# A change to a kernel

A Trainium2 kernel in Tile. Each change is traced through the code before it is run; then its result is given, and at the end why.

## The inputs

From the reference program:

~~~python
D_MODEL = 1024
BATCH = 1
SEQ = 512
DEPTH = 2
N_A_LAYERS = DEPTH // 2
N_B_LAYERS = DEPTH - N_A_LAYERS
A_HEADS = 8
A_HEAD_DIM = 128
A_WIDTH = A_HEADS * A_HEAD_DIM
A_CONV = 4
A_CHUNK = 64
B_HEADS = 16
B_GROUPS = 2
B_HPG = B_HEADS // B_GROUPS
B_HEAD_DIM = 64
B_WIDTH = B_HEADS * B_HEAD_DIM
N_BRANCH = 3
L_CMP = 32
CMP_STRIDE = 16
CMP_HIDDEN = 256
L_SLC = 64
N_SEL = 16
WINDOW = 512
Q_BLOCK = 64
NUM_BUCKETS = 32
MAX_DISTANCE = 128
EPS = 1e-6
NEG_INF = -1e30
SEL_BOOST = 1e9
kernel_name = "yoco_deltanet_nsa_hybrid"
_drawn_inputs = setup_inputs
def setup_inputs(seed: int = 0) -> dict:
    key = jax.random.key(seed)
    ks = jax.random.split(key, 24)
    f32 = jnp.float32
    def nrm(k, shape, scale):
        return jax.random.normal(k, shape, f32) * scale
    a_cols = 4 * A_WIDTH + 2 * A_HEADS
    b_cols = 4 * B_WIDTH + N_BRANCH * B_HEADS
    dt = jnp.exp(jax.random.uniform(ks[9], (N_A_LAYERS, A_HEADS), f32, math.log(1e-3), math.log(1e-1)))
    return {
        "x": nrm(ks[0], (BATCH, SEQ, D_MODEL), 1.0),
        "c": nrm(ks[1], (BATCH, D_MODEL), 1.0),
        "rel_bias": nrm(ks[2], (NUM_BUCKETS, B_HEADS), 0.3),
        "ada_w": nrm(ks[3], (DEPTH, D_MODEL, 3 * D_MODEL), 0.5 * D_MODEL ** -0.5),
        "ada_b": nrm(ks[4], (DEPTH, 3 * D_MODEL), 0.02),
        "norm_g": 1.0 + nrm(ks[5], (DEPTH, D_MODEL), 0.02),
        "a_in_w": nrm(ks[6], (N_A_LAYERS, D_MODEL, a_cols), D_MODEL ** -0.5),
        "a_conv_w": nrm(ks[7], (N_A_LAYERS, A_CONV, 3 * A_WIDTH), A_CONV ** -0.5),
        "a_A_log": jnp.log(jax.random.uniform(ks[8], (N_A_LAYERS, A_HEADS), f32, 1.0, 16.0)),
        "a_dt_bias": dt + jnp.log(-jnp.expm1(-dt)),
        "a_onorm_g": 1.0 + nrm(ks[10], (N_A_LAYERS, A_HEAD_DIM), 0.02),
        "a_out_w": nrm(ks[11], (N_A_LAYERS, A_WIDTH, D_MODEL), A_WIDTH ** -0.5),
        "kv_norm_g": 1.0 + nrm(ks[12], (D_MODEL,), 0.02),
        "kv_w": nrm(ks[13], (D_MODEL, 6 * B_GROUPS * B_HEAD_DIM), D_MODEL ** -0.5),
        "cmp_pos_k": nrm(ks[14], (L_CMP, B_HEAD_DIM), 0.1),
        "cmp_pos_v": nrm(ks[15], (L_CMP, B_HEAD_DIM), 0.1),
        "cmp_k_w1": nrm(ks[16], (L_CMP * B_HEAD_DIM, CMP_HIDDEN), (L_CMP * B_HEAD_DIM) ** -0.5),
        "cmp_k_w2": nrm(ks[17], (CMP_HIDDEN, B_HEAD_DIM), CMP_HIDDEN ** -0.5),
        "cmp_v_w1": nrm(ks[18], (L_CMP * B_HEAD_DIM, CMP_HIDDEN), (L_CMP * B_HEAD_DIM) ** -0.5),
        "cmp_v_w2": nrm(ks[19], (CMP_HIDDEN, B_HEAD_DIM), CMP_HIDDEN ** -0.5),
        "b_in_w": nrm(ks[20], (N_B_LAYERS, D_MODEL, b_cols), D_MODEL ** -0.5),
        "b_out_w": nrm(ks[21], (N_B_LAYERS, B_WIDTH, D_MODEL), B_WIDTH ** -0.5),
        "final_g": 1.0 + nrm(ks[22], (D_MODEL,), 0.02),
    }
def setup_inputs(seed=0):
    import zlib
    import numpy as np
    out = dict(_drawn_inputs(seed))
    spreads = {}
    factors = {'rel_bias': 6.507,
     'ada_b': 3.477,
     'norm_g': 7.825,
     'a_onorm_g': 8.0,
     'kv_norm_g': 8.0,
     'cmp_pos_k': 8.0,
     'cmp_pos_v': 8.0,
     'cmp_k_w1': 5.271,
     'cmp_k_w2': 5.335,
     'final_g': 2.826}
    for name, (base, spread) in spreads.items():
        noise = np.random.default_rng([zlib.crc32(name.encode()), seed]).standard_normal(out[name].shape)
        drawn = base * np.exp(spread * noise) if base else spread * noise
        out[name] = __import__('jax').numpy.asarray(drawn.astype(out[name].dtype))
    for name, factor in factors.items():
        out[name] = (out[name] * factor).astype(out[name].dtype)
    return out
~~~

## The kernel

This version passes the check below. Parts that the changes do not touch are left out, as marked.

~~~python
from contextlib import ExitStack
from functools import partial
import numpy as np
import concourse.bass as bass
import concourse.tile as tile
from concourse import mybir
from concourse._compat import with_exitstack
F32 = mybir.dt.float32
F32R = mybir.dt.float32r
BF = mybir.dt.bfloat16
AF = mybir.ActivationFunctionType
ALU = mybir.AluOpType
AX = mybir.AxisListType
P = 128
T = 512
KT = 8
EPS = 1e-6
CST = {}
def _consts():
    parts = []
    def add(name, a):
        a = np.asarray(a, np.float32).reshape(P, -1)
        off = sum(x.shape[1] for x in parts)
        parts.append(a)
# ... lines 25 to 35 left out
def V(ap, off, dims):
    return bass.AP(tensor=ap.tensor, offset=ap.offset + off, ap=[list(ap.ap[0])] + [list(d) for d in dims])
def bc(ap, n):
    return ap.unsqueeze(len(ap.shape)).to_broadcast(list(ap.shape) + [n])
@with_exitstack
def tile_hybrid_trunk(ctx: ExitStack, tc: tile.TileContext, A, out, dbg=None):
    nc = tc.nc
    dbg = dbg or {}
    def pool(name, bufs, space=None):
        kw = {} if space is None else {"space": space}
        return ctx.enter_context(tc.tile_pool(name=name, bufs=bufs, **kw))
    cp = pool("const", 1)
    big = pool("big", 1)
    wp = pool("wp", 2)
    tp = pool("tmp", 11)
    pd = pool("psd", 2, bass.MemoryType.PSUM)
    pm = pool("psm", 3, bass.MemoryType.PSUM)
    dr = pool("scr", 1, bass.MemoryType.DRAM)
    def dump(name, ap):
        if name in dbg:
            nc.sync.dma_start(dbg[name], ap)
# ... lines 57 to 60 left out
    def tt(eng, o, a, b, op):
        eng.tensor_tensor(out=o, in0=a, in1=b, op=op)
    def act(o, i, fn=AF.Copy, **kw):
        nc.scalar.activation(o, i, fn, **kw)
    def tmp(name, shape=(P, T), dt=F32):
        return tp.tile(list(shape), dt, name=name, tag="t")
# ... lines 67 to 70 left out
    def arena(tag, name, dt=F32):
        return big.tile([P, 4096], dt, name=name, tag=tag)
    def by8(t):
        return t.rearrange("p (k t) -> p k t", k=8)
    def by84(t):
        return t.rearrange("p (h n f) -> p h n f", h=8, n=4)
    ident = cp.tile([P, P], F32, name="ident")
    ones = cp.tile([P, P], F32, name="ones")
    colp = cp.tile([P, A["cols"].shape[1]], F32, name="colp")
    rows = cp.tile([P, 16], F32, name="rows")
    pos = cp.tile([P, 2, 16], F32, name="pos")
    w2 = cp.tile([P, 2, 2, 64], F32, name="w2")
    rbt = cp.tile([33, 16], F32, name="rbt")
    nc.sync.dma_start(colp, A["cols"])
    nc.vector.memset(ones, 1.0)
    class Shared:
        def __init__(self, name):
            self.t, self.o = cp.tile([P, 1920], F32, name=name, tag="phase"), 0
# ... lines 89 to 107 left out
    epst = cp.tile([P, 1], F32, name="epst")
    nc.vector.memset(epst, EPS)
    arenas = {t: arena(t, "ar" + t) for t in "AKNYX"}
    V_ = big.tile([P, 4096], F32, name="arV", tag="V")
    arenas["V"] = V_
    def load_w(src):
        raw = wp.tile([P, KT, P], F32, name="wraw", bufs=3)
        nc.sync.dma_start(raw, src)
        return raw
    def split_w(raw, on_pool=4, parts=None, split=False, src=None):
        hi, lo = parts or (wp.tile([P, KT, P], F32R, name=n, bufs=3) for n in ("whi", "wlo"))
        if src is not None:
            act(hi, raw)
            act(lo, hi.bitcast(F32), scale=-1.0)
            nc.gpsimd.dma_start(lo, src, accum_op=ALU.add)
            return hi, lo
        q = 2 if split else KT
        act(hi[:, :q], raw[:, :q])
        if split:
            nc.vector.tensor_copy(hi[:, q:], raw[:, q:])
        h = KT - on_pool
        if split:
            tt(nc.vector, lo[:, :2], raw[:, :2], hi[:, :2].bitcast(F32), ALU.subtract)
            tt(nc.vector, lo[:, 2:h], raw[:, 2:h], hi[:, 2:h].bitcast(F32), ALU.subtract)
        elif h:
            tt(nc.vector, lo[:, :h], raw[:, :h], hi[:, :h].bitcast(F32), ALU.subtract)
        if h < KT:
            tt(nc.gpsimd, lo[:, h:], raw[:, h:], hi[:, h:].bitcast(F32), ALU.subtract)
        return hi, lo
    def dense_steps(src, xh, xl, name, on_pool=4, raw=None, parts=None, tag="d", done=None, ahead=True, adds=False):
        raw = raw if raw is not None else load_w(src)
        if ahead:
            yield None
        wh, wl = split_w(raw, on_pool, parts, src=src if adds else None)
        if ahead:
            yield None
        ps = (pd if tag == "d" else pm).tile([P, T], F32, name=name, tag=tag)
        for k in range(KT):
            nc.tensor.matmul(ps, wh[:, k], xh[:, k], start=(k == 0), stop=False)
            yield ps
            nc.tensor.matmul(ps, wl[:, k], xh[:, k], start=False, stop=False)
            yield ps
            nc.tensor.matmul(ps, wh[:, k], xl[:, k], start=False, stop=(k == KT - 1))
            if k == KT - 1 and done:
                done(ps)
            yield ps
    def gate_steps(src, xh, xl, name, done):
        raw = load_w(src)
        yield None
        w = wp.tile([P, KT, P], F32R, name="whi", bufs=3)
        act(w[:, :, 0:64], raw[:, :, 0:64])
        tt(nc.vector, w[:, :, 64:128], raw[:, :, 0:64], w[:, :, 0:64].bitcast(F32), ALU.subtract)
        yield None
        ps = pd.tile([P, T], F32, name=name, tag="d")
        for k in range(KT):
            for x in (xh, xl):
                nc.tensor.matmul(ps, w[:, k], x[:, k], start=(k == 0 and x is xh), stop=(k == KT - 1 and x is xl))
                if k == KT - 1 and x is xl:
                    done(ps)
                yield ps
    def dense(*a, **kw):
        for ps in dense_steps(*a, ahead=False, **kw):
            pass
        return ps
    todo, later, clock = [], [], [0]
    def after(n, f):
        later.append((clock[0] + n, f))
# ... lines 175 to 183 left out
    chain = []
    class Ahead:
        def __init__(self, steps, early=False):
            self.steps, self.n, self.stage, self.i, self.early = steps, 0, 0, len(chain), early
            chain.append(self)
        def go(self, stage):
            while self.stage < stage:
                next(self.steps)
                self.stage += 1
        def __iter__(self):
            return self
        def __next__(self):
            self.go(2)
            self.n += 1
            near, far = (chain[self.i + i] if self.i + i < len(chain) else None for i in (1, 2))
            if self.n == 2 and near:
                near.go(2)
            if self.n == 4 and far:
                far.go(2 if far.early else 1)
            if self.n == 6 and self.i + 3 < len(chain):
                if chain[self.i + 3].early:
                    chain[self.i + 3].go(1)
            return next(self.steps)
    def fill(n):
        while n > 0 and todo:
            if next(todo[0], None) is None:
                todo.pop(0)
# ... lines 211 to 213 left out
    def residual(wsrc, h_, l_, gate, xin, xout, name, after, tags="dddddddd"):
        sums = []
        def done(j, ps):
# ... lines 217 to 221 left out
            else:
                sums.append(sq)
            after(j)
        return [dense_steps(wsrc[j], h_, l_, f"{name}{j}", tag=tags[j], done=partial(done, j)) for j in range(3, KT)], sums, done
    nsmall = [0]
    def rsqrt(dst, src, scale):
        nsmall[0] += 1
        shape = list(src.shape)
        x = tp.tile(shape, F32, name=f"nx{nsmall[0]}", tag="nx", bufs=2)
        w = tp.tile(shape, F32, name=f"nw{nsmall[0]}", tag="nw", bufs=2)
        ts(nc.vector, x, src, scale, EPS)
# ... lines 233 to 235 left out
        for _ in range(3):
            stt(w, dst, -0.5, dst, ALU.mult, ALU.mult)
            tt(nc.vector, w, w, x, ALU.mult)
            stt(dst, w, 1.5, dst, ALU.add, ALU.mult)
    mod = cp.tile([P, 2, 24], F32, name="mod")
    csil = cp.tile([P, 8], F32, name="csil")
    act(csil, c_col, AF.Exp, scale=-1.0)
    nc.vector.tensor_scalar_add(csil, csil, 1.0)
    nc.vector.reciprocal(csil, csil)
    tt(nc.vector, csil, csil, c_col, ALU.mult)
    scb = cp.tile([P, KT, 32], F32, name="scb", tag="scb")
    nc.vector.tensor_copy(scb, bc(csil, 32))
    part, due, loaded = [None], [], []
    pieces = iter(range(32))
    def ada_end():
        while loaded:
            loaded.pop(0)()
        while due:
            due.pop(0)()
    def ada_piece(space=None):
        i = next(pieces)
        while due:
            due.pop(0)()
        q, k = i // 4, i % 4 * 2
        l, q = ((0, 4), (0, 5), (1, 2), (1, 3), (1, 0), (1, 1), (1, 4), (1, 5))[q]
        if space is None:
            w = wp.tile([P, 2, T], F32, name=f"aw{i}", tag="wraw", bufs=3)
        else:
            w = space[:, i % 2 * 1024:][:, :1024].rearrange("p (a f) -> p a f", a=2)
        nc.sync.dma_start(w, A["ada_w"][l, q][:, k:k + 2])
        def add():
            if k == 0:
                part[0] = tp.tile([P, T], F32, name=f"ap{i}", tag="ap", bufs=1) if space is None else space[:, 2048:][:, :T]
            for e in range(2):
                c = csil[:, k + e:k + e + 1]
                if k + e == 0:
                    act(part[0], w[:, e], scale=c)
                else:
                    stt(part[0], w[:, e], c, part[0], ALU.mult, ALU.add)
            if k == 6:
                due.append(partial(finish, part[0]))
        def finish(part):
            ps = bank(f"as{i}")
            for j in range(4):
                nc.tensor.transpose(ps[:, j], part[:, j * P:(j + 1) * P], ident)
            m = mod[:, l, 4 * q:4 * q + 4]
            nc.vector.tensor_reduce(out=m, in_=ps, axis=AX.X, op=ALU.add)
            tt(nc.vector, m, m, adab[:, l, 4 * q:4 * q + 4], ALU.add)
        while loaded:
            loaded.pop(0)()
        loaded.append(add)
    xT = by8(arenas["A"])
    xsrc = A["xT"].rearrange("(k p) t -> p k t", p=P)
    spaces = [arena(t, f"as{t}") for t in ("xh", "xl")]
    wk = [arenas[t].rearrange("p (k c) -> p k c", k=KT) for t in "XV"]
    chunks = [spaces[k // 4][:, k % 4 * 1024:][:, :1024].rearrange("p (k f) -> p k f", k=KT) for k in range(KT)]
    for k in range(KT):
        nc.sync.dma_start(chunks[k], A["ada_s"][k])
        if k == 0:
# ... lines 295 to 300 stand in the diff
        act(r, r, AF.Exp, scale=-0.5)
        return r
    gs = cp.tile([P, 2, KT], F32, name="gs")
    kT = by8(arenas["K"])
    xh, xl = by8(arena("N", "xsh", F32R)), by8(arena("Y", "xsl", F32R))
    open_ps = [(pd if i < 2 else pm).tile([P, T], F32, name=f"pc{i}", tag="d" if i < 2 else "s") for i in range(4)]
    acc = tmp("rs0acc")
    order = lambda *e: tc.manual_schedule(engines={getattr(mybir.EngineType, n) for n in e})
    ordered = ExitStack()
    ordered.enter_context(order("PE"))
    adab1 = cp.tile([P, 8], F32, name="adab1")
    nc.vector.tensor_scalar_add(adab1, adab[:, 0, 8:16], 1.0)
    def square(k):
        sq = acc if k == 0 else tmp(f"rs0sq{k}")
        act(sq, xT[:, k], AF.Square)
        if k:
            tt(nc.vector, acc, acc, sq, ALU.add)
    sums0 = {}
    def gain_sums(k):
        with tc.high_priority(offset=200):
            ps = pm.tile([P, P], F32, name=f"gain{k}", tag="m")
            for i in range(KT):
                g = i % 4
                nc.tensor.matmul(ps[32 * g:32 * g + 32], scb[:, i], chunks[k][:, i], start=(i < 4), stop=(i >= 4), tile_position=(0, 32 * g))
            sums0[k] = tmp(f"gainp{k}", (P, P))
            act(sums0[k], ps)
    def gain(k):
        with tc.high_priority(offset=200):
            ps = pm.tile([P, P], F32, name=f"gainc{k}", tag="m")
            nc.tensor.transpose(ps, sums0[k], ident)
            g = gs[:, 0, k:k + 1]
            nc.vector.tensor_reduce(out=g, in_=V(ps, 0, [[32, 4]]), axis=AX.X, op=ALU.add)
            nc.vector.tensor_scalar(out=g, in0=g, scalar1=adab1[:, k:k + 1], scalar2=normg[:, 0, k:k + 1], op0=ALU.add, op1=ALU.mult)
            act(xh[:, k], xT[:, k], scale=g)
            stt(xl[:, k], xT[:, k], g, xh[:, k].bitcast(F32), ALU.mult, ALU.subtract)
    parts0 = {}
    def key_weights(k):
        if k % 2 == 0:
            parts0[k] = [wp.tile([P, 2, T], F32R, name=n, bufs=3) for n in ("whi", "wlo")]
        hi, lo = (t[:, k % 2] for t in parts0[k - k % 2])
# ... lines 341 to 346 stand in the diff
        hi, lo = key_weights(k)
        if k + 1 < KT:
            gain_sums(k + 1)
        for i, (w, x) in enumerate(((hi, xh), (lo, xh), (hi, xl))):
            for c, ps in enumerate(open_ps):
                nc.tensor.matmul(ps, w[:, c * P:(c + 1) * P], x[:, k], start=(i == 0 and k == 0), stop=(i == 2 and k == KT - 1))
            if i == 0 and k + 1 < KT:
                gain(k + 1)
        for j in ((), (), (0,), (1, 2), (3, 4), (5, 6, 7), (), ())[k]:
            square(j)
        if k == 5:
# ... lines 358 to 369 stand in the diff
        nc.sync.dma_start(t, A[n])
    cw = convw[:, 0:8]
    edge, bsum = cp.tile([P, 8, 3], F32, name="edge"), cp.tile([P, 8], F32, name="bsum")
    tt(nc.vector, edge[:, :, 1], cw[:, :, 0], cw[:, :, 1], ALU.add)
    tt(nc.vector, edge[:, :, 0], edge[:, :, 1], cw[:, :, 2], ALU.add)
    nc.vector.tensor_copy(edge[:, :, 2], cw[:, :, 0])
    tt(nc.vector, bsum, edge[:, :, 0], cw[:, :, 3], ALU.add)
    def taps(ct, dst, src):
        act(dst, src, scale=convw[:, ct, 3:4])
        for k in range(3):
# ... lines 380 to 395 stand in the diff
            ps = pm.tile([P, T], F32, name=f"shift{i}", tag="m")
            for k in range(KT):
                g = k % 4
                nc.tensor.matmul(ps[32 * g:32 * g + 32], scb[:, k], shw[i][:, k], start=(k < 4), stop=(k >= 4), tile_position=(0, 32 * g))
            sums0[i] = tmp(f"shiftp{i}")
            act(sums0[i], ps)
    def shift(i):
        with tc.high_priority(offset=200):
            ps = bank(f"shiftc{i}")
            for j in range(4):
                nc.tensor.transpose(ps[:, j], sums0[i][:, j * P:(j + 1) * P], ident)
            m = mod[:, 0, 4 * i:4 * i + 4]
            nc.vector.tensor_reduce(out=m, in_=V(ps, 0, [[P, 4], [32, 4]]), axis=AX.X, op=ALU.add)
            tt(nc.vector, m, m, adab[:, 0, 4 * i:4 * i + 4], ALU.add)
# ... lines 410 to 438 stand in the diff
        for i in range(4):
            h = 4 * half + i
            ready(16 + h)
            sq.append(tmp(f"sq{src.name}{h}"))
            act(sq[i], src[:, h], AF.Square)
        return sq
    def sumsq_part(sq, ps, half):
        for i in range(4):
            nc.tensor.matmul(ps[32 * i:32 * i + 32], C("sel32").rearrange("p (j c) -> p j c", j=2)[:, half], sq[i],
                             start=(half == 0), stop=(half == 1), tile_position=(0, 32 * i))
    def sumsq_cols(ps, dst, name, between=0, also=()):
        sr = tmp("ssr" + name)
        act(sr, ps)
        for f in also:
            f()
        fill(between)
        ps = bank("sst" + name)
        for n in range(4):
            nc.tensor.transpose(ps[:, n], sr[:, n * P:(n + 1) * P], ident)
        for j in range(2):
            nc.vector.tensor_copy(dst[:, 4 * j:4 * j + 4], V(ps, j, [[32, 4], [P, 4]]))
    def tbl(name):
        return ta(8, 4)
    vN = by84(arenas["V"])
    vT = {}
    silu, silu_at = {}, {}
    def ready(ct):
        while todo and (ct not in silu or clock[0] < silu_at[ct] + 26):
            fill(3)
        settle(silu[ct])
    def conv_steps(ct, dst, on_pool, adds=False, first=False):
        def taps_of(ps):
            act(dst, ps, scale=convw[:, ct, 3:4])
            for k in range(3):
                s = 3 - k
                stt(dst[:, s:], ps[:, :T - s], convw[:, ct, k:k + 1], dst[:, s:], ALU.mult, ALU.add)
        def done(ps):
            if first:
                with tc.high_priority(offset=800):
                    taps_of(ps)
            else:
                taps_of(ps)
# ... lines 481 to 487 stand in the diff
    def with_pieces(steps):
        for i, s in enumerate(steps):
            if i == 13:
                ada_piece()
            yield s
        ada_piece()
    def value(h):
        vT[h] = tmp(f"vT{h}")
        steps = conv_steps(8 + h, vT[h], 8, adds=True, first=h < 3)
        yield from steps if h < 4 else with_pieces(steps)
    def value_rows(h):
        ready(8 + h)
        ps = bank(f"vt{h}")
        for n in range(4):
            nc.tensor.transpose(ps[:, n], vT[h][:, n * P:(n + 1) * P], ident)
        for n in range(4):
            act(vN[:, h, n], ps[:, n], scale=rkb[:, h, n:n + 1])
    zT = by8(arenas["X"])
    zslot = lambda h: (h + 4) % 8
    qT = xT
    def gate_proj(h):
# ... lines 509 to 523 stand in the diff
        yield None
        w0[j] = split_w(raw, src=A["wO"][j])
        yield None
# ... lines 527 to 532 stand in the diff
    psab = pm.tile([P, T], F32, name="psab", tag="m")
    for k in range(KT):
        g = k % 4
        nc.tensor.matmul(psab[32 * g:32 * g + 32], wab[:, k], xT[:, k], start=(k < 4), stop=(k >= 4), tile_position=(0, 32 * g))
    abp = tmp("abp")
    act(abp, psab)
    taps(7, kT[:, 7], kn[7])
    fill(4)
    ps = bank("psab2")
    for n in range(4):
        nc.tensor.transpose(ps[:, n], abp[:, n * P:(n + 1) * P], ident)
    abt = ta(16, 4)
    beta, gg, tx, te, tu = tbl("beta"), tbl("gg"), tbl("tx"), tbl("te"), tbl("tu")
    egc, gcc, erest, egl = tbl("egc"), tbl("gcc"), tbl("erest"), tbl("egl")
    fl = lambda a: a.rearrange("p h n -> p (h n)")
    ksq = by8(arenas["V"])
    def bias_of_keys(i):
        ps = pm.tile([P, T], F32, name=f"bk{i}", tag="m")
        for k in range(KT):
            g = k % 4
            nc.tensor.matmul(ps[32 * g:32 * g + 32], shb[:, k], wk[i][:, k], start=(k < 4), stop=(k >= 4), tile_position=(0, 32 * g))
        part = tmp(f"bkp{i}")
        nc.vector.tensor_copy(part, ps)
        return part
    def keys(i, part):
        h = slice(4 * i, 4 * i + 4)
        ps = bank(f"bkc{i}")
        for j in range(4):
            nc.tensor.transpose(ps[:, j], part[:, j * P:(j + 1) * P], ident)
        nc.vector.tensor_reduce(out=bk[:, h], in_=V(ps, 0, [[P, 4], [32, 4]]), axis=AX.X, op=ALU.add)
        tt(nc.vector, edge[:, h], edge[:, h], bc(bk[:, h], 3), ALU.mult)
        tt(nc.vector, kT[:, h, 0:3], kT[:, h, 0:3], edge[:, h], ALU.subtract)
        tt(nc.vector, bsum[:, h], bsum[:, h], bk[:, h], ALU.mult)
        for h in range(4 * i, 4 * i + 4):
            act(kT[:, h], kT[:, h], AF.Silu, bias=bsum[:, h:h + 1])
            if h == 4 * i + 3:
                for j in range(4 * i, h + 1):
                    act(ksq[:, j], kT[:, j], AF.Square)
    with tc.high_priority(offset=400):
        nc.vector.tensor_reduce(out=abt, in_=V(ps, 0, [[1, 16], [P, 4], [32, 4]]), axis=AX.X, op=ALU.add)
        tt(nc.vector, tx, abt[:, 8:16], bc(rows[:, 8:16], 4), ALU.add)
        stt(te, tx, -1.0, tx, ALU.mult, ALU.max)
        act(te, te, AF.Exp, scale=-1.0)
        act(beta, abt[:, 0:8], AF.Exp, scale=-1.0)
        nc.vector.tensor_scalar_add(tu, te, 1.0)
        act(gg, tu, AF.Ln)
        stt(te, tu, -1.0, te, ALU.add, ALU.subtract)
        nc.vector.reciprocal(tu, tu)
        tt(nc.vector, te, te, tu, ALU.mult)
        tt(nc.vector, gg, gg, te, ALU.subtract)
        stt(gg, tx, 0.0, gg, ALU.max, ALU.add)
        stt(gg, gg, -1.0, bc(nA, 4), ALU.mult, ALU.mult)
        nc.vector.tensor_scalar_add(beta, beta, 1.0)
        nc.vector.reciprocal(beta, beta)
        dump("beta", beta)
        dump("g", gg)
    with tc.high_priority(offset=400):
        part0 = bias_of_keys(0)
    fill(4)
    with tc.high_priority(offset=400):
# ... lines 593 to 595 left out
    with tc.high_priority(offset=400):
        psg = pm.tile([P, 4, 32], F32, name="psg", tag="m")
        for i, m in enumerate((C("cum"), C("cumc"), C("rest"), ones)):
# ... lines 599 to 602 left out
    with tc.high_priority(offset=400):
# ... lines 604 to 616 left out
    arenas["N"] = arena("N", "arN2")
    Nm = by84(arenas["N"])
    def decay_prep(h, low):
        e, src = Nm[:, h], bank(f"gb{h}{low}", "s" if low else "m")
        for n in range(4):
            q = 4 * h + n
            nc.tensor.matmul(src[:, n], pick[:, q:q + 1].to_broadcast([96, P]), gb, start=True, stop=True)
        tt(nc.vector, e, src, bc(gcc[:, h], P), ALU.subtract)
# ... lines 625 to 628 left out
    pss = pm.tile([P, T], F32, name="ssk", tag="m")
    for h in range(8):
        with tc.high_priority(offset=400):
# ... lines 632 to 638 left out
    with tc.high_priority(offset=400):
# ... lines 640 to 651 left out
    dump("kT", kT)
    Y = by84(arenas["Y"])
    inv, late_v = arenas["X"], arenas["V"]
    y = arenas["Y"]
# ... lines 656 to 658 left out
    for h in range(8):
        with tc.high_priority(offset=400):
            ps = bank(f"kk{h}", "s")
            for n in range(4):
                kc = kT[:, h, n * P:(n + 1) * P]
# ... lines 664 to 672 left out
    with tc.high_priority(offset=400):
# ... lines 674 to 700 left out
    Y4 = Y.rearrange("p h n f -> p (h n) f")
    Yd = NI.rearrange("p (q f) -> p q f", f=32)
    with tc.high_priority(offset=400):
# ... lines 704 to 712 left out
    pss = pm.tile([P, T], F32, name="ssq", tag="s")
    nc.gpsimd.memset(arenas["Y"][:, :2560], 0.0)
    nc.gpsimd.memset(arenas["Y"][:, 2560:], 0.0)
    blk = [(slice(64 * p, 64 * p + 32), slice(64 * p + 32, 64 * p + 64)) for p in range(2)]
    lo, hi = slice(0, 64), slice(64, 128)
    at = lambda ps, r, i, n: ps[r, 4 * i + n]
# ... lines 719 to 721 left out
    def double():
        for G in range(2):
            ps = pm.tile([P, 16, 32], F32, name=f"dbl{G}", tag="s")
            t2.append(tmp(f"t2{G}", (P, 16, 32)))
            for p, (a, b) in enumerate(blk):
# ... lines 727 to 733 left out
        for G in range(2):
            s4 = slice(4 * G, 4 * G + 4)
            ps = pm.tile([P, 16, 32], F32, name=f"dbx{G}", tag="m")
            for p, (a, b) in enumerate(blk):
# ... lines 738 to 742 left out
            nc.vector.tensor_copy(Y[blk[1][0], s4, :, blk[1][1]], four(ps[blk[1][0]]))
            nc.vector.tensor_copy(X[b, s4, :, 0:32], four(ps[b]))
            nc.vector.tensor_copy(Y[a, s4, :, b], four(ps[a]))
            fill(18)
        for G in range(2):
            for j in range(2):
                ps = pm.tile([64, 2, 4, 64], F32, name=f"dbm{G}{j}", tag="s")
                t3.append(tmp(f"t3{G}{j}", (64, 2, 4, 64)))
                for i, h, n in hn[G][8 * j:8 * j + 8]:
                    nc.tensor.matmul(ps[:, i % 2, n], Nm[hi, h, n, lo], Y[hi, h, n, hi], start=True, stop=True, tile_position=(64, 0))
                nc.vector.tensor_copy(t3[-1], ps)
            fill(8 if G == 0 else 4)
        for G in range(2):
            for j in range(2):
# ... lines 757 to 763 left out
                nc.vector.tensor_copy(Y[lo, h0:h0 + 2, :, hi], ps)
                fill(4)
    dump("Y", Y)
    def attn(G):
        hs = range(4 * G, 4 * G + 4)
        for h in hs:
            ready(16 + h)
            ps = bank(f"qk{h}")
            for n in range(4):
                nc.tensor.matmul(ps[:, n], kT[:, h, n * P:(n + 1) * P], qT[:, h, n * P:(n + 1) * P], start=True, stop=True)
            tt(nc.vector, At[:, h], ps, At[:, h], ALU.mult)
    S = cp.tile([P, 8, P], F32, name="S", tag="S")
    sso = tbl("sso")
    junk = ta(P)
    first = partial(tc.high_priority, offset=600)
    def scan_step(n, G, f, mid=()):
# ... lines 780 to 783 left out
        if n < 3:
            psk = bank(f"kt{n}{G}")
            for i, h in enumerate(hs):
                nc.tensor.transpose(psk[:, i], kT[:, h, c], ident)
            kd = tmp(f"kd{n}{G}", (P, 4, P))
            with first():
                tt(nc.vector, kd, psk, bc(erest[:, sl4, n], P), ALU.mult)
        if n > 0:
            psa, psq = bank(f"ks{n}{G}", "s"), bank(f"qs{n}{G}", "s")
            for i, h in enumerate(hs):
                nc.tensor.matmul(psa[:, i], kT[:, h, c], S[:, h], start=True, stop=True)
            for i, h in enumerate(hs):
                nc.tensor.matmul(psq[:, i], qT[:, h, c], S[:, h], start=True, stop=True)
            r = tmp(f"r{n}{G}", (P, 4, P))
            with first():
                for i, h in enumerate(hs):
# ... lines 800 to 803 left out
            if n < 3:
                tt(nc.gpsimd, S[:, sl4], S[:, sl4], bc(egl[:, sl4, n], P), ALU.mult)
# ... lines 806 to 808 left out
        for i, h in enumerate(hs):
            nc.tensor.matmul(psv[:, i], Y[:, h, n], r[:, i], start=True, stop=True)
        vp = tmp(f"vp{n}{G}", (P, 4, P))
        with first():
            nc.vector.tensor_copy(vp, psv)
        fill(f[1])
        if n > 0:
            for i, h in enumerate(hs):
                act(vN[:, h, n], psq[:, i], scale=egc[:, h, n:n + 1])
        if n < 3:
            psu = bank(f"su{n}{G}", "s")
            for i, h in enumerate(hs):
                nc.tensor.matmul(psu[:, i], kd[:, i], vp[:, i], start=True, stop=True)
            with first():
# ... lines 823 to 827 left out
        for i, h in enumerate(hs):
# ... lines 829 to 833 left out
        for i, h in enumerate(hs):
            act(junk, vN[:, h, n], AF.Square, accum_out=sso[:, h, n:n + 1])
        fill(f[2])
    def scan_norm(G, n0, n1):
# ... lines 838 to 842 left out
        for n in range(n0, n1):
            if G:
                tt(nc.vector, vN[:, sl4, n], vN[:, sl4, n], bc(rs[:, :, n - n0], P), ALU.mult)
# ... lines 846 to 849 left out
        ps = bank(f"oT{n}{G}")
# ... lines 851 to 871 left out
    for j in range(2):
        nc.gpsimd.dma_start(oneh[j], A["oneh"][:, 320 * j:320 * j + 320])
    x1 = by8(arenas["K"])
    x1d = dr.tile([KT, P, T], F32, name="x1d")
    sh, sl = by8(arena("A", "sh", F32R)), by8(arena("N", "sl", F32R))
# ... lines 877 to 881 left out
    with tc.high_priority(offset=300):
# ... lines 883 to 889 left out
        act_order.close()
        fill(13)
        for n in range(4):
            scan_step(n, 0, (5, 8, 10))
            if n % 3 == 0:
                sumsq_part(squares(qT, n // 3), pss, n // 3)
# ... lines 896 to 912 left out
        y1 += [by8(arena("xh", "yh", F32R)), by8(arena("xl", "yl", F32R))]
        for n in range(4):
            scan_split(n, 0)
        tiles, sums, x1_done = residual(A["wO"], *y1, mod[:, 0, 16:24], lambda j: x1[:, j], lambda j: x1[:, j], "x1", after_x1, "ddsddddd")
        p0 = []
        def some(j, ks, c, stop):
            wh, wl = w0[j]
            for k in ks:
                nc.tensor.matmul(p0[j][:, c], wh[:, k], y1[0][:, k, c], start=(k == 0), stop=False)
                yield 1
                nc.tensor.matmul(p0[j][:, c], wl[:, k], y1[0][:, k, c], start=False, stop=False)
                yield 1
                nc.tensor.matmul(p0[j][:, c], wh[:, k], y1[1][:, k, c], start=False, stop=stop and k == KT - 1)
                yield 1
        every, most, rest = slice(0, T), slice(0, 2 * P), slice(2 * P, T)
        todo += outs[:2]
        scan_step(2, 1, (2, 10, 2), [lambda: bias_windows(oneh)])
        scan_norm(1, 0, 2)
        def early_chunks():
# ... lines 932 to 935 left out
            todo.extend(some(j, range(4, 8), most, False) for j in range(2))
            todo.append(outs[2])
# ... lines 938 to 946 left out
        tiles = [Ahead(t) for t in tiles]
        for j in range(3):
            run(some(j, range(4, 8), rest, True))
            if j == 0:
                tiles[0].go(2)
# ... lines 952 to 955 left out
    dump("x1", x1)
    rs1, rs1l = tmp("rs1"), tmp("rs1l")
    rs1p = pm.tile([P, T], F32, name="rs1p", tag="m")
    h1h, h1l = by8(arena("xh", "h1h", F32R)), by8(arena("xl", "h1l", F32R))
    def modulated(k):
        tt(nc.vector, x1[:, k], x1[:, k], rs1p, ALU.mult)
        g, b = gs[:, 1, k:k + 1], mod[:, 1, k:k + 1]
        h = pm.tile([P, T], F32, name=f"h1{k}", tag="m")
# ... lines 964 to 966 left out
    NK = 128 + 32 + T + T
    kc = big.tile([P, 2, 2, NK], F32R, name="kc", tag="V")
    tk = [tmp(f"tk{i}", (P, 2, 256)) for i in range(2)]
    vb = cp.tile([P, 2, 4, P], F32, name="vb", tag="S")
    zsl = by8(arenas["Y"])
# ... lines 972 to 974 left out
    def w1_load(i, c4, dst):
        if dst is None:
            w1[i, c4] = flat(load_w(A["w1"][i, c4]))
        else:
            w1[i, c4] = dst
            tc.keep_in_program_order(nc.sync.dma_start(dst.rearrange("p (k f) -> p k f", k=KT), A["w1"][i, c4]))
# ... lines 981 to 998 left out
    def shared(j):
        def done(ps):
            if j < 2:
# ... lines 1002 to 1005 left out
                for g in range(2):
                    tt(nc.gpsimd, blk[j][:, :, 32 * g:32 * g + 31], V(tk[j], 256 * g, [[1, 16], [8, 31]]), bc(pos[:, j], 31), ALU.add)
                    nc.vector.memset(blk[j][:, :, 32 * g + 31], 0.0)
            elif j in (2, 4):
                off = 160 if j == 2 else 672
                tt(nc.vector, ps, ps, rs1, ALU.mult)
                key_rows(ps, slice(off, off + T))
# ... lines 1013 to 1019 left out
        return dense_steps(A["wKV"][j], sh, sl, f"kv{j}", 8, tag="s" if j == 2 else "d", done=done)
# ... lines 1021 to 1025 left out
    pta, ptb = by8(arena("A", "pta")), by8(arena("N", "ptb"))
    sbx = arenas["X"].rearrange("p (a b) -> p a b", b=1024)
# ... lines 1028 to 1039 left out
    wB = A["wB"]
    yf = by8(arenas["K"])
    qs, zs, pts, pcs, heads = {}, {}, {}, [], {}
    def query_b(pr):
        def done(ps):
            for e in range(2):
                q = tp.tile([P, T], F32R, name=f"qs{pr}{e}", tag="t")
# ... lines 1047 to 1050 left out
        return dense_steps(wB[4 * pr], h1h, h1l, f"q{pr}", done=done)
    def gate_b(pr, b):
        def done(ps):
# ... lines 1054 to 1059 left out
        return dense_steps(wB[4 * pr + 1 + b], h1h, h1l, f"z{pr}{b}", done=done)
    class Head:
        def __init__(self, h):
# ... lines 1063 to 1065 left out
            for a in range(4):
                nc.sync.dma_start(self.th[32 * a:32 * a + 32], bass.AP(tensor=row.tensor, offset=row.offset + 127 - 32 * a, ap=[[639, 32], [1, T]]))
# ... lines 1068 to 1070 left out
        def score(self, qb, lo, n, name):
            ps = pm.tile([P, T], F32, name=f"{name}{self.h}{qb}", tag="s")
# ... lines 1073 to 1077 left out
        def softmax(self, qb):
# ... lines 1079 to 1084 left out
            bw = th[:, T - n:]
# ... lines 1086 to 1102 left out
            for i, (src, lo, hi) in enumerate(pieces):
                acc = m(2) if i == len(pieces) - 1 else m(3)
                biased(ss[:, lo:hi], src, bw[:, lo:hi], acc, init)
# ... lines 1106 to 1128 left out
    def attend(pr, br, zi):
        g = pr // 4
        po = pm.tile([P, T], F32, name=f"o{pr}{br}", tag="m")
# ... lines 1132 to 1145 left out
    def branch_sum(pr, pct, last):
        z0 = yf[:, pr]
        po = pm.tile([P, T], F32, name=f"oc{pr}", tag="m")
# ... lines 1149 to 1156 left out
    of = arenas["X"].rearrange("p (n c) -> p n c", n=4)
# ... lines 1158 to 1168 left out
    def to_rows(j, n0, n1):
# ... lines 1170 to 1177 left out
        rows_due.append(turned)
    def turn_rows():
        while rows_due:
            rows_due.pop(0)()
    def x2_done(j, ps, n0, n1):
# ... lines 1183 to 1185 left out
        stt(x2[j][:, c], ps[:, c], mod[:, 1, 16 + j:17 + j], xin1[j][:, c], ALU.mult, ALU.add)
# ... lines 1187 to 1196 left out
    def x2_steps(j, parts=None):
        xin1[j] = tmp(f"xj{j}")
        nc.sync.dma_start(xin1[j], x1d[j])
        yield from dense_steps(wP[j], *y2, f"x2{j}", tag="ddsssddd"[j], parts=parts, done=lambda ps: x2_done(j, ps, 0, 4))
    wP = A["wP"]
    last = []
    def early():
        y2.extend([by8(arena("xh", "y2h", F32R)), by8(arena("xl", "y2l", F32R))])
        for j in range(6):
            y_split(j)
        last.extend(Ahead(x2_steps(j)) for j in range(3))
        for j in range(3):
            for _ in range(18):
                next(last[j])
                yield 1
    def x2_halves():
        w, ps = {}, {}
        for n0 in (0, 2):
            c = slice(n0 * P, n0 * P + 2 * P)
            for j in late:
                if n0 == 0:
                    xin1[j] = tmp(f"xj{j}")
                    nc.sync.dma_start(xin1[j], x1d[j])
                    w[j] = split_w(load_w(wP[j]))
                    ps[j] = (pd if j < 7 else pm).tile([P, T], F32, name=f"x2{j}", tag="d" if j < 7 else "s")
# ... lines 1222 to 1232 left out
    rf = cp.tile([P, 4], F32, name="rf")
    def finish_rows(n0):
        s = slice(n0, n0 + 2)
        ps = pm.tile([P, 4], F32, name=f"ssf{n0}", tag="m")
# ... lines 1237 to 1246 left out
        for n in (n0, n0 + 1):
# ... lines 1248 to 1250 left out
            for i, c in enumerate((slice(0, 512), slice(512, 1024))):
# ... lines 1252 to 1266 left out
    with ordered:
        onesr, parts = tmp("onesr", (P, P), F32R), []
        act(onesr, ones)
        for i, s in enumerate((acc, sq)):
# ... lines 1271 to 1273 left out
            parts.append((h, l))
        pss = pm.tile([P, T], F32, name="x1ss", tag="s")
        kv = [Ahead(shared(j)) for j in range(6)]
        pg = {}
        gates_b = Ahead(gate_steps(A["wB"][32], h1h, h1l, "pg", lambda ps: pg.update(ps=ps)))
        q_first = Ahead(query_b(0))
        jobs = [[Ahead(t) for t in ([query_b(pr + 1)] if pr < 7 else []) + [gate_b(pr, b) for b in range(3)]] for pr in range(8)]
# ... lines 1281 to 1284 left out
        stt(gs[:, 1], mod[:, 1, 8:16], 1.0, normg[:, 1], ALU.add, ALU.mult)
        for i, (h, l) in enumerate(parts):
# ... lines 1287 to 1291 left out
        for c4 in range(2):
            for i in range(2):
                w1_load(i, c4, arenas["X"][:, 1024 * (2 * c4 + i):][:, :1024])
        w1_load(0, 2, arenas["Y"][:, 3072:])
# ... lines 1296 to 1300 left out
        for i in range(2):
            w1_load(i, 3, arenas["X"][:, 1024 * i:][:, :1024])
# ... lines 1303 to 1311 left out
        ps = pg["ps"]
# ... lines 1313 to 1343 left out
        for i in range(len(units) + LAG):
            if i < len(units):
                pr, e, qb = units[i]
                if i % 8 == 0:
                    todo.extend(jobs[pr])
                    todo.extend([early()] if pr == 7 else [])
                    if i == 0:
                        fill(14)
                if i % 4 == 0:
                    heads[2 * pr + e] = Head(2 * pr + e)
                heads[2 * pr + e].softmax(qb)
                fill(share[qb])
            if i >= LAG:
                pr, e, qb = units[i - LAG]
                heads[2 * pr + e].turn(qb)
# ... lines 1359 to 1371 left out
        spare = arena("V", "wx", F32R).rearrange("p (s k f) -> p s k f", s=4, k=KT)
        for j in (3, 4):
            last.append(Ahead(x2_steps(j, (spare[:, 2 * j - 6], spare[:, 2 * j - 5]))))
# ... lines 1375 to 1379 left out
        for t in last[:4]:
            run(t)
            if len(rows_due) > 2:
                rows_due.pop(0)()
        for _ in range(10):
            next(last[4])
        rows_due.pop(0)()
        run(last[4])
        rows_due.pop(0)()
        x2_halves()
_NAMES = ("xT", "ident", "cst", "cols", "rows", "ada_w", "ada_s", "wab", "wA", "wS", "wO", "rb", "oneh", "wKV", "pos", "w2", "w1", "wB", "wP")
# ... lines 1391 to 1401 left out
def pack(I):
    f = lambda n: np.asarray(I[n])
    col = lambda a: a.reshape(-1, P).T
# ... lines 1405 to 1407 left out
    order = np.concatenate([aw[:, 1024:2048], aw[:, 2048:3072], aw[:, 0:1024], aw[:, 3072:4096]], 1)
# ... lines 1409 to 1418 left out
    for p in range(8):
        bcols.append(bw[:, P * p:P * p + P])
        for b in range(3):
            o = 1024 * (b + 1) + P * p
            bcols.append(bw[:, o:o + P])
    bg = np.zeros((1024, P), np.float32)
    bg[:, :48] = bw[:, 4096:]
    bcols.append(bg)
    big = np.full((1, 16), 1e30, np.float32)
    pos = [f(n).reshape(16, P).T for n in ("cmp_pos_k", "cmp_pos_v")]
    w1 = [f(n).reshape(4, 4, P, 256).transpose(0, 2, 1, 3).reshape(4, P, KT, P) for n in ("cmp_k_w1", "cmp_v_w1")]
    w2 = [f(n).reshape(2, P, 64).transpose(1, 0, 2) for n in ("cmp_k_w2", "cmp_v_w2")]
    A = {
        "xT": f("x")[0].T, "ident": np.eye(P), "cst": _CONST, "cols": cols,
        "rows": np.concatenate([f("a_A_log")[0], f("a_dt_bias")[0]]),
        "ada_w": f("ada_w").reshape(2, KT, P, 6, T).transpose(0, 3, 2, 1, 4),
        "ada_s": f("ada_w")[0, :, 1024:2048].reshape(KT, P, KT, P).transpose(2, 1, 0, 3),
        "wab": ab.reshape(KT, P, 32).transpose(1, 0, 2),
        "wA": wt(order), "wS": order[:, :512].reshape(KT, P, T), "wO": wt(f("a_out_w")[0]),
# ... lines 1438 to 1441 left out
    return {k: np.ascontiguousarray(A[k], dtype=np.float32) for k in _NAMES}
def kernel(**inputs):
    import concourse.bacc as bacc
    from concourse.bass_utils import run_bass_kernel_spmd
# ... lines 1446 to 1450 left out
    out = nc.dram_tensor("out_0_dram", (1, T, 1024), F32, kind="ExternalOutput").ap()
# ... lines 1452 to 1455 left out
~~~

## The check

Each version is built for the chip and then run in the instruction-level simulator with its race detector on. The run must end, and the outputs must be finite and agree with the reference within bounds. A version can fail by a data race, a semaphore race, a deadlock, NaN or inf, wrong values, a read of memory that it has not written, or a refusal by the build. The simulator fills memory that was never written with NaN and refuses most reads of bytes that still belong to an earlier tile. Tile gives a tile its slot at its first write; tiles of one tag take their slots in the order in which the code first writes them, while other ready work may be reordered; a deadlock over slots is found when the kernel is built.

## Change 1, to the kernel above

~~~diff
--- before.py
+++ after.py
@@ -295,6 +295,9 @@
             nc.sync.dma_start(ident, A["ident"])
         nc.sync.dma_start(xT[:, k], xsrc[:, k])
         nc.sync.dma_start(wk[0][:, k], A["wS"][k])
+    raws = [wk[1][:, :, h * P:(h + 1) * P] for h in range(4)]
+    for h in range(4):
+        nc.sync.dma_start(raws[h], A["wA"][4 + h])
     def rows_rstd(ps, name):
         r = tmp(name)
         act(r, ps, AF.Ln, bias=epst, scale=1.0 / 1024)
@@ -341,6 +344,9 @@
         act(hi, wk[0][:, k])
         tt(nc.gpsimd if k % 2 else nc.vector, lo, wk[0][:, k], hi.bitcast(F32), ALU.subtract)
         return hi, lo
+    keyw = {}
+    def key_split(h):
+        keyw[h] = split_w(raws[h - 4], src=A["wA"][h])
     gain_sums(0)
     gain(0)
     for k in range(KT):
@@ -358,12 +364,11 @@
             ps0 = pm.tile([P, T], F32, name="rs0ps", tag="m")
             nc.tensor.matmul(ps0, ones, acc, start=True, stop=True)
             rs0 = rows_rstd(ps0, "rs0")
+        if k in (4, 6, 7):
+            key_split({4: 4, 6: 5, 7: 6}[k])
     shw = [arena(t, f"sh{t}").rearrange("p (k f) -> p k f", k=KT) for t in ("xh", "xl")]
-    raws = []
-    for h in range(4):
-        raws.append(wk[1][:, :, h * P:(h + 1) * P])
-        nc.sync.dma_start(raws[h], A["wA"][4 + h])
-        for k in range(0, KT, 2) if h < 2 else ():
+    for h in range(2):
+        for k in range(0, KT, 2):
             nc.sync.dma_start(shw[h][:, k:k + 2], A["ada_w"][0, h][:, k:k + 2])
     nc.sync.dma_start(rows, A["rows"].partition_broadcast(P))
     for t, n in ((cst, "cst"), (wab, "wab"), (rbt, "rb"), (pos, "pos"), (w2, "w2")):
@@ -380,16 +385,16 @@
             s = 3 - k
             stt(dst[:, s:], src[:, :T - s], convw[:, ct, k:k + 1], dst[:, s:], ALU.mult, ALU.add)
     kn = {}
-    def key(h, *between):
-        between = list(between)
-        if h < 4:
-            ps = open_ps[h]
-        else:
-            for i, ps in enumerate(dense_steps(None, xsh, xsl, f"pc{h}", 2, raw=raws[h - 4], ahead=False)):
-                if i % 12 == 11 and between:
-                    between.pop(0)()
+    def key(h):
+        ps = open_ps[h]
         kn[h] = tmp(f"kn{h}")
         tt(nc.vector, kn[h], ps, rs0, ALU.mult)
+    def key_products(h, ks):
+        if ks[0] == 0:
+            open_ps.append(pd.tile([P, T], F32, name=f"pc{h}", tag="d"))
+        for k in ks:
+            for w, x, i in ((0, xsh, 0), (0, xsl, 1), (1, xsh, 2)):
+                nc.tensor.matmul(open_ps[h], keyw[h][w][:, k], x[:, k], start=(k == 0 and i == 0), stop=(k == KT - 1 and i == 2))
     xsh, xsl = xh, xl
     def shift_sums(i):
         with tc.high_priority(offset=200):
@@ -410,29 +415,10 @@
     def shifted(i):
         for k in range(4 * i, 4 * i + 4):
             act(xT[:, k], xT[:, k], AF.Identity, scale=gs[:, 0, k:k + 1], bias=mod[:, 0, k:k + 1])
+    def shifted_parts(i):
+        for k in range(4 * i, 4 * i + 4):
             act(xh[:, k], xT[:, k])
             tt(nc.gpsimd if k % 2 else nc.vector, xl[:, k], xT[:, k], xh[:, k].bitcast(F32), ALU.subtract)
-    for h in range(4):
-        key(h)
-    for k in range(KT):
-        tt(nc.gpsimd, xT[:, k], xT[:, k], rs0, ALU.mult)
-    key(4, partial(shift_sums, 0), partial(shift, 0))
-    taps(0, kT[:, 0], kn[0])
-    taps(1, kT[:, 1], kn[1])
-    key(5, partial(shift_sums, 1), partial(shift, 1))
-    xh, xl = by8(arena("xh", "xh", F32R)), by8(arena("xl", "xl", F32R))
-    shifted(0)
-    taps(2, kT[:, 2], kn[2])
-    taps(3, kT[:, 3], kn[3])
-    shifted(1)
-    key(6)
-    key(7)
-    for h in range(4, 7):
-        taps(h, kT[:, h], kn[h])
-    dump("h", xT)
-    arenas["Y"] = arena("Y", "arY2")
-    shb = cp.tile([P, KT, 32], F32, name="shb", tag="scb")
-    nc.vector.tensor_copy(shb, bc(mod[:, 0, 0:8], 32))
     bk = cp.tile([P, 8], F32, name="bk")
     def squares(src, half):
         sq = []
@@ -481,7 +467,7 @@
             silu[ct] = lambda: act(dst, dst, AF.Silu)
             silu_at[ct] = clock[0]
             after(22, silu[ct])
-        return dense_steps(A["wA"][ct], xh, xl, f"pc{ct}", on_pool, done=done, adds=adds)
+        yield from dense_steps(A["wA"][ct], xh, xl, f"pc{ct}", on_pool, done=done, adds=adds)
     def run(steps):
         for _ in steps:
             pass
@@ -509,15 +495,13 @@
         def done(ps):
             act(zT[:, zslot(h)], ps, AF.Silu)
         steps = dense_steps(A["wA"][24 + h], xh, xl, f"pz{h}", 8, done=done, adds=True)
+        yield from steps if h < 4 else with_pieces(steps)
+    def query(h):
+        steps = conv_steps(16 + h, qT[:, h], 0, adds=True, first=h == 3)
         return steps if h < 4 else with_pieces(steps)
-    def query(h):
-        steps = conv_steps(16 + h, qT[:, h], 0, adds=h > 1, first=h == 3)
-        return steps if h < 4 else with_pieces(steps)
-    act_order = ExitStack()
-    act_order.enter_context(order("Activation"))
     for f, heads in ((query, (0, 1, 2)), (gate_proj, (0, 1, 2)), (query, (3,)), (value, (0,)), (gate_proj, (3,)), (value, (1, 2, 3)), (query, (4, 5, 6, 7)), (value, (4, 5, 6, 7)),
                      (gate_proj, (4, 5, 6, 7))):
-        todo += [Ahead(f(h), early=f is not query or h > 1) for h in heads]
+        todo += [Ahead(f(h), early=True) for h in heads]
     w0 = {}
     def ahead_x1(j):
         raw = load_w(A["wO"][j])
@@ -527,6 +511,47 @@
         p0.append((pd if j < 2 else pm).tile([P, T], F32, name=f"x1{j}", tag="d" if j < 2 else "s"))
         yield from some(j, range(4), every, False)
     outs = [Ahead(ahead_x1(j), early=True) for j in range(3)]
+    act_order = ExitStack()
+    act_order.enter_context(order("Activation"))
+    near, far = range(4), range(4, 8)
+    with order("DVE"):
+        for h in range(4):
+            key(h)
+        for k in range(KT):
+            tt(nc.gpsimd, xT[:, k], xT[:, k], rs0, ALU.mult)
+        key_products(4, near)
+        taps(0, kT[:, 0], kn[0])
+        shift_sums(0)
+        taps(1, kT[:, 1], kn[1])
+        key_products(4, far)
+        key_split(7)
+        shift(0)
+        key(4)
+        taps(2, kT[:, 2], kn[2])
+        key_products(5, near)
+        shifted(0)
+        shift_sums(1)
+        xh, xl = by8(arena("xh", "xh", F32R)), by8(arena("xl", "xl", F32R))
+        shifted_parts(0)
+        taps(3, kT[:, 3], kn[3])
+        key_products(5, far)
+        shift(1)
+        key(5)
+        chain[0].go(2)
+        shifted(1)
+        key_products(6, range(KT))
+        shifted_parts(1)
+        key(6)
+        chain[1].go(2)
+        taps(4, kT[:, 4], kn[4])
+        key_products(7, range(KT))
+        key(7)
+        taps(5, kT[:, 5], kn[5])
+        taps(6, kT[:, 6], kn[6])
+    dump("h", xT)
+    arenas["Y"] = arena("Y", "arY2")
+    shb = cp.tile([P, KT, 32], F32, name="shb", tag="scb")
+    nc.vector.tensor_copy(shb, bc(mod[:, 0, 0:8], 32))
     fill(7)
     nA = cp.tile([P, 8], F32, name="nA")
     act(nA, rows[:, 0:8], AF.Exp)
~~~

### Trace

1. Hunks in order.
 - Hunk 1: `raws` becomes four views of `wk[1]` (arena V), loaded right after the `wS` loads.
 - Hunk 2: `key_split(h)` calls `split_w(raws[h - 4], src=A["wA"][h])` (tags whi/wlo, 3 slots each).
 - Hunk 3: it is called at k = 4, 6, 7 for h = 4, 5, 6; the old `raws` loads go.
 - Hunk 4: `key` only evacuates; `key_products` appends a "d" bank to `open_ps`.
 - Hunk 5: `shifted` is split in two; the old key sequence is removed.
 - Hunk 6: `conv_steps` becomes a generator.
 - Hunk 7: `gate_proj` becomes a generator, all queries get `adds=True`, and every Ahead is early.
 - Hunk 8: a new sequence in `order("DVE")`, with the ACT order opened before it.

2. Hunk 1. The raws DMAs write arena V, tile `arV`, before any printed reader. The views `wk[1][:, :, h*128:(h+1)*128]` have shape [128, 8, 128] and are disjoint. `bias_of_keys(1)` still reads `wk[1]` later under the same tile, and `vN`/`ksq` write V only afterwards, so the moved load overwrites nothing printed.

3. Does `key_split` compute the same halves? `act(hi, raw)`, `act(lo, hi.bitcast(F32), scale=-1.0)`, then `nc.gpsimd.dma_start(lo, src, accum_op=ALU.add)` gives lo = w − hi. `raws[h-4]` was loaded from `A["wA"][h]`, the same array used as `src`. The Trainium skill on DMA ties accumulate and a float32r destination to the GpSimd queue, which is the queue used. It also warns that an accumulate must not sit beside another access of its bytes. Here the ACT write and the matmul reads of `lo` are both on one Tile tile, so Tile orders them on both sides.

4. Can the whi/wlo slots lock? The first writes, in code order, are p0, p2, p4, s4, p6, s5, s6, s7, c0, c1, c2, with p = `parts0`, s = key splits and c = chain.
 - s4 (end of k=4) needs a slot: p0's last matmuls were at k=1.
 - p6 (k=6) takes p2's, last used at k=3.
 - s5 (end of k=6) takes p4's, last used at k=5.
 - s6 (end of k=7): s4 and s5 are live, and p6's last matmul is the k=7 product just emitted, so p6's slot frees.
 - s7 follows `key_products(4, far)`, the last reader of s4.
 - c0 (`chain[0].go(2)`) follows `key_products(5, far)`, releasing s5.
 - c1 follows `key_products(6, range(KT))`, releasing s6.
 - c2 is called at n=4 of chain[0] inside `fill(7)`, after `key_products(7, ...)`, releasing s7.
 Every release lies earlier in code than the write that needs it. PE is in program order, so no wait points forward.

5. Do the PSUM "d" banks (2 slots) hold? `open_ps[0]` and `[1]` hold both until `key(0)` and `key(1)` read them. pc4 takes one. pc5's first product comes after `key(4)`, and the other initial bank is free as well. pc6 begins after `key(5)`, pc7 after `key(6)`. The first query bank opens in `fill(7)`, after `key(7)`. The appends land at index 4, 5, 6, 7, matching `open_ps[h]`.

6. Is accumulation right? For h=4, `near` covers k=0..3 with `start` only at k=0, i=0. `far` covers 4..7 with `stop` at k=7, i=2. The interposed work between the two calls (`taps(0)`, `shift_sums(0)`, `taps(1)`) uses tag "m" or no PSUM, so no other start falls in that bank. The Trainium skill states that a first_mm clears bits only over its own bank and quadrants. The three products are hi·xsh, hi·xsl and lo·xsh, as in `dense_steps`.

7. Are xsh/xsl intact when key products 6 and 7 run? They are arenas N and Y. `shifted` writes xT (A) and `shifted_parts` writes new tiles in tags xh/xl. `arenas["Y"] = arena("Y", "arY2")` comes after the block, and N is renewed later still. These bytes survive.

8. Tags xh/xl have one slot each. The new `xh`, `xl` are first written in `shifted_parts(0)`, which needs `shw[0]` and `shw[1]` released. Their readers are `shift_sums(0)` and `shift_sums(1)`, both emitted earlier; `shift_sums(1)` stands directly before the arena line. With ACT and PE in program order, the opposite placement would have waited on itself; this one does not.

9. Inputs of `shifted(i)`: `mod[:, 0, 4i:4i+4]` is written in `shift(i)`, emitted before `shifted(i)` for both i. `gs[:, 0, k]` was written in `gain`. The multiply of xT by rs0 on GpSimd precedes in code. `sums0[i]` is written in `shift_sums(i)`, before `shift(i)`. No unwritten read appears.

10. Lazy binding. The Aheads are now built before `xh, xl` are rebound. Would query(0) capture the old xsh tiles? `conv_steps` contains `yield from`, so its `dense_steps(..., xh, xl, ...)` runs at the first `next`. `gate_proj` and `value` are generators too. The first `next` is `chain[0].go(2)`, after the rebinding, so the new tiles are used. `shifted_parts` likewise reads the closure at call time, whereas `gain` ran earlier with the old binding.

11. Other counters. Tag "t" has 11 slots: at the peak rs0, kn0..kn3 and shiftp0 give 6, and each taps call releases one. The last reads are `key(7)` for rs0 and `taps(7)` for kn7. wraw: c0 and c1 load two of three slots, freed once `act(hi, raw)` ends. After that, early loading keeps self, near and far at three whi, with chain[i+3] going only to stage 1. The pieces count does not change: queries, values and gates 4 to 7 still pass through `with_pieces`.

12. Three engines in code order (PE, ACT, DVE): could they cross? Each waits only for instructions earlier in code. SP loads wait on earlier releases (`shw` on chunk reads by `gain_sums`), and GpSimd work waits on the same. Thus no cycle forms. `order("DVE")` closes inside `act_order`, which closes at its existing place, so the nesting is last-in first-out.

13. query(0) writes `qT[:, 0]`, which is `xT[:, 0]`, and `psab` reads xT. The query's `done` fires at product 24, while only `fill(7)` precedes `psab`. The read therefore comes first in code, and Tile holds the later write.

14. Forecast: nothing found fails. The riskiest access is the fourth live split pair, s6 and s7. It is closed by the k=7 matmuls on p6 and by `key_products(4, far)` before `key_split(7)`. What remains is the unseen behaviour of nested manual schedules.

Verdict before the run: it passes the check (chance of passing: 83 in 100).

### Result

The version passed the check. It also gave the right result on a Trainium2 chip.

## Why change 1 passed

A near version deadlocked:

~~~text
DeadlockException: Deadlock detected!
Tile phb_3436 (needed by I-3437, InstMemset from kernel.py::1285) is waiting for a slot of tag 'phase' of pool 'const' (bufs=1); all of that tag's slots are held by pha_84.
Tile arN2_861 (needed by I-879, InstTensorTensor from kernel.py::62) is waiting for a slot of tag 'N' of pool 'big' (bufs=1); all of that tag's slots are held by xsh_133.
Tile gb3True_910 (needed by I-911, InstMatmult from kernel.py::648) is waiting for a slot of tag 's' of pool 'psm' (bufs=3); all of that tag's slots are held by gb0True_874, gb1True_886, gb2True_898.
[cut]
~~~

From that version to this one:

~~~diff
--- before.py
+++ after.py
@@ -468,5 +468,5 @@
             silu_at[ct] = clock[0]
             after(22, silu[ct])
-        return dense_steps(A["wA"][ct], xh, xl, f"pc{ct}", on_pool, done=done, adds=adds)
+        yield from dense_steps(A["wA"][ct], xh, xl, f"pc{ct}", on_pool, done=done, adds=adds)
     def run(steps):
         for _ in steps:
@@ -496,5 +496,5 @@
             act(zT[:, zslot(h)], ps, AF.Silu)
         steps = dense_steps(A["wA"][24 + h], xh, xl, f"pz{h}", 8, done=done, adds=True)
-        return steps if h < 4 else with_pieces(steps)
+        yield from steps if h < 4 else with_pieces(steps)
     def query(h):
         steps = conv_steps(16 + h, qT[:, h], 0, adds=True, first=h == 3)
~~~

The change builds the `todo` list of `Ahead(f(h), early=True)` before the line `xh, xl = by8(arena("xh", "xh", F32R)), by8(arena("xl", "xl", F32R))`. At that moment `xh, xl` still name the `xsh`, `xsl` tiles in tags N and Y. With `yield from` in `conv_steps` and `gate_proj`, the call `dense_steps(..., xh, xl, ...)` is evaluated only at the first `next` of each generator, the earliest being `chain[0].go(2)`, after the rebinding.

The near version had `return` in both, so the queries and gates captured the old tiles when the list was built. `value` was a generator already. The old tile therefore kept readers later in code than the first write of `arN2`, and the message shows it: `arN2_861` waits for tag `N`, held by `xsh_133`. The three banks `gb0True_874`, `gb1True_886` and `gb2True_898` wait likely on the `decay_prep` subtraction into that arena, so `gb3True_910` finds no slot. PE, kept in code order, then never reaches the matmuls that would release `xsh_133`.

The earlier passing kernel used `return` safely because its list stood after the rebinding. The deciding rule is Python's argument evaluation in the code, together with the slot rule in the message.

The trace in hindsight. The forecast was right, and step 10 decided it: it asked whether query(0) captures the old tiles and closed that with `yield from`.

Step 14 is false in "the fourth live split pair, s6 and s7": whi and wlo have `bufs=3`, so at most three are live. Also, s6 and s7 are two pairs, as step 4's own count shows. It named that as the riskiest access, although the near version broke at step 10's place.

Step 2 rested on a left-out line: only `bias_of_keys(0)` is printed as a call. Step 12's claim that each engine waits only on earlier code was partly a guess about manual schedules. The pass settles that doubt for the build and the simulator. Step 8's "would have waited on itself" was not shown: the new `xl` would wait for the matmuls of `shift_sums(1)`, but nothing printed makes those matmuls wait for `xl`.

To carry over. When a change builds a list of step generators ahead of a line that rebinds a tile name, check for each builder whether the name is read at the call or at the first `next`. A plain `return f(tile)` captures the old tile and keeps its slot held.
